# A change to a kernel

A Trainium2 kernel in raw Bass. Each change is traced through the code before it is run; then its result is given, and at the end why.

## The inputs

From the reference program:

~~~python
D_MODEL = 2048
BATCH = 1
SEQ = 256
DEPTH = 2
GLA_H = 4
GLA_DK = 64
GLA_DV = 128
GLA_GATE_RANK = 16
GLA_GATE_TAU = 16.0
GLA_CHUNK = 16
SSD_DINNER = 512
SSD_HD = 64
SSD_H = SSD_DINNER // SSD_HD
SSD_G = 2
SSD_N = 128
SSD_CONV = 4
SSD_CONV_DIM = SSD_DINNER + 2 * SSD_G * SSD_N
SSD_CHUNK = 64
MLA_H = 4
MLA_NOPE = 128
MLA_ROPE = 64
MLA_QK = MLA_NOPE + MLA_ROPE
MLA_V = 128
MLA_Q_LORA = 384
MLA_KV_LORA = 128
DIL_H = 4
DIL_HD = 128
DIL_CONFIGS = ((128, 1), (512, 4), (2048, 16))
DIL_MAX_W = 2048
Q_BLOCK = 128
ROPE_THETA = 10000.0
EPS = 1e-6
D_MIX = GLA_H * GLA_DV + SSD_DINNER + MLA_H * MLA_V + DIL_H * DIL_HD
IN_WIDTHS = (GLA_H * GLA_DV, SSD_DINNER, MLA_H * MLA_V, DIL_H * DIL_HD,
             GLA_H * GLA_DK, GLA_H * GLA_DK, GLA_H * GLA_DV, GLA_GATE_RANK,
             SSD_CONV_DIM, SSD_H,
             MLA_Q_LORA, MLA_KV_LORA, MLA_ROPE,
             DIL_H * DIL_HD, DIL_H * DIL_HD, DIL_H * DIL_HD)
N_IN = sum(IN_WIDTHS)
def setup_inputs(seed: int = 0) -> dict:
    key = jax.random.key(seed)
    ks = jax.random.split(key, 24)
    def nrm(k, shape, scale):
        return jax.random.normal(k, shape, jnp.float32) * scale
    def gain(k, n):
        return 1.0 + nrm(k, (DEPTH, n), 0.02)
    x = nrm(ks[0], (BATCH, SEQ, D_MODEL), 1.0)
    offs = jax.random.randint(ks[1], (BATCH, 1), 0, SEQ, dtype=jnp.int32)
    positions = offs + jnp.arange(SEQ, dtype=jnp.int32)[None, :]
    dt0 = jnp.exp(jax.random.uniform(ks[2], (DEPTH, SSD_H), jnp.float32, math.log(1e-3), math.log(1e-1)))
    return {
        'x': x,
        'positions': positions,
        'ln_g': gain(ks[3], D_MODEL),
        'w_in': nrm(ks[4], (DEPTH, D_MODEL, N_IN), D_MODEL ** -0.5),
        'w_out': nrm(ks[5], (DEPTH, D_MIX, D_MODEL), D_MIX ** -0.5),
        'gla_gate_w2': nrm(ks[6], (DEPTH, GLA_GATE_RANK, GLA_H * GLA_DK), GLA_GATE_RANK ** -0.5),
        'gla_gate_b': nrm(ks[7], (DEPTH, GLA_H * GLA_DK), 0.1),
        'gla_norm_g': gain(ks[8], GLA_DV),
        'ssd_conv_w': nrm(ks[9], (DEPTH, SSD_CONV, SSD_CONV_DIM), SSD_CONV ** -0.5),
        'ssd_conv_b': nrm(ks[10], (DEPTH, SSD_CONV_DIM), 0.02),
        'ssd_dt_bias': dt0 + jnp.log(-jnp.expm1(-dt0)),
        'ssd_A_log': jnp.log(jax.random.uniform(ks[11], (DEPTH, SSD_H), jnp.float32, 1.0, 16.0)),
        'ssd_D': 1.0 + nrm(ks[12], (DEPTH, SSD_H), 0.1),
        'ssd_norm_g': gain(ks[13], SSD_DINNER),
        'mla_q_norm_g': gain(ks[14], MLA_Q_LORA),
        'mla_kv_norm_g': gain(ks[15], MLA_KV_LORA),
        'mla_w_uq': nrm(ks[16], (DEPTH, MLA_Q_LORA, MLA_H * MLA_QK), MLA_Q_LORA ** -0.5),
        'mla_w_ukv': nrm(ks[17], (DEPTH, MLA_KV_LORA, MLA_H * (MLA_NOPE + MLA_V)), MLA_KV_LORA ** -0.5),
        'mla_q_head_g': gain(ks[18], MLA_QK),
        'mla_k_head_g': gain(ks[19], MLA_QK),
        'dil_q_g': gain(ks[20], DIL_HD),
        'dil_k_g': gain(ks[21], DIL_HD),
    }
def setup_inputs(seed=0):
    import zlib
    import numpy as np
    out = dict(_drawn_inputs(seed))
    spreads = {}
    factors = {'gla_gate_b': 3.525,
     'gla_norm_g': 7.82,
     'ssd_conv_b': 3.194,
     'ssd_norm_g': 4.186,
     'mla_q_norm_g': 8.0,
     'mla_kv_norm_g': 8.0,
     'mla_q_head_g': 8.0,
     'mla_k_head_g': 8.0,
     'dil_q_g': 8.0,
     'dil_k_g': 8.0}
    for name, (base, spread) in spreads.items():
        noise = np.random.default_rng([zlib.crc32(name.encode()), seed]).standard_normal(out[name].shape)
        drawn = base * np.exp(spread * noise) if base else spread * noise
        out[name] = jnp.asarray(drawn.astype(out[name].dtype))
    for name, factor in factors.items():
        out[name] = (out[name] * factor).astype(out[name].dtype)
    return out
~~~

## The kernel

This version passes the check below. Parts that the changes do not touch are left out, as marked.

~~~python
from contextlib import ExitStack
import numpy as np
import concourse.bass as bass
from concourse import mybir
ALU = mybir.AluOpType
ACT = mybir.ActivationFunctionType
AX = mybir.AxisListType
F32 = mybir.dt.float32
F32R = mybir.dt.float32r
U8 = mybir.dt.uint8
I32 = mybir.dt.int32
P = 128
S, D, DEPTH = 256, 2048, 2
T = S // P
KT = D // P
# ... lines 16 to 31 left out
GA, GB, GC, GD = range(4)
# ... lines 33 to 40 left out
WB = 512
NARROW = (3072, 384), (3456, 384), (3840, 344)
BLOCKS = [("u", N_GATE + c, WB) for c in (0, 1024, 1536, 2048, 512, 2560)]
# ... lines 44 to 50 left out
N_INB = len(BLOCKS)
OUT_BLOCK = {}
for _c in range(D // WB):
    OUT_BLOCK[len(BLOCKS)] = _c
    BLOCKS.append(("out", _c * WB, WB))
UK = 2
UPB = KT // UK
UNITS = len(BLOCKS) * UPB
U_OUT = N_INB * UPB
SLOTS = [[n] for n in range(48)]
for _n in range(48, 80, 4):
    SLOTS += [[_n], [_n + 1], [_n + 2, _n + 3]]
SLOTS += [[n] for n in range(80, UNITS + 8)]
assert len(SLOTS) == UNITS
UNIT_OF = {s: n for n, slots in enumerate(SLOTS) for s in slots}
N_SLOTS = len(UNIT_OF)
# ... lines 67 to 69 left out
for _, _, _w in BLOCKS:
    for _ in range(UPB):
        UNIT_AT.append(UNIT_AT[-1] + P * UK * _w)
PROJ = [("q", k, MLA_H * MLA_QK) for k in range(MLA_QL // P)] + [("kv", MLA_QL // P, MLA_H * (MLA_NOPE + MLA_V))]
# ... lines 74 to 81 stand in the diff
PER_LAYER = len(STREAM)
RAW, SPLIT = 4, 4
assert PER_LAYER % RAW == 0 and PER_LAYER % SPLIT == 0
PIECES = [[(0, 1), (1, 2)] + [(k, k + 2) for k in range(2, KT, 2)]] + [[(k, k + 4) for k in range(0, KT, 4)]] * (DEPTH - 1)
PIECE_BASE = [sum(map(len, PIECES[:l])) for l in range(DEPTH + 1)]
# ... lines 87 to 119 left out
def unit_order(w_in, w_out, w_uq, w_ukv):
    blocks = [
        (w_out if kind == "out" else w_in)[:, k0 * P:(k0 + UK) * P, c0:c0 + w]
        .reshape(DEPTH, UK, P, w).transpose(0, 2, 1, 3).reshape(DEPTH, -1)
        for kind, c0, w in BLOCKS for k0 in range(0, KT, UK)]
    return np.concatenate(blocks + [w_uq.reshape(DEPTH, -1), w_ukv.reshape(DEPTH, -1)], axis=1)
# ... lines 126 to 135 left out
PE_AT = {"gla lr": 19, "gla z": 21}
for _n in range(8):
    PE_AT[f"gla level {_n}"] = 26 + 2 * _n
PE_AT |= {"gla out": 45, "ssd cum": 50, "ssd gcol": 54, "ssd CB": 56,
# ... lines 140 to 147 stand in the diff
               "mla cT": ("dve", "mla cT"), "mla qT": ("act", "mla qT"), "mla kT": ("act", "mla kT"), "mla rT": ("act", "mla rT")}
LAST_READER |= {f"gla level {n}": ("dve", f"gla merge {n}") for n in range(1, 8)}
LAST_READER |= {f"mla {w} {t}": ("act", f"mla {w} {t}") for w in ("q", "kv") for t in range(2)}
for _m in ("mla", "dil"):
# ... lines 152 to 162 stand in the diff
CONSTS_LOAD = 10
ROWS_LOAD = [60, 61, 62, 63]
PARAMS_LOAD = [20, 4]
ORDER = {
    "pe":
        "gla lr, gla z, gla level 0, gla level 1, gla level 2, gla level 3, gla level 4, gla level 5, "
# ... lines 169 to 175 stand in the diff
        "ssd eA, ssd ln, conv 3 1, gla rs sum, conv 3 0, evac 5, ssd silu 1, "
        "mla crs sum, ssd gcol, ssd silu 0, evac 6, ssd exp 0, mla cT, ssd xD, ssd exp 1, mla q 0, evac 7, mla q 1, mla rs 0 sum, "
        "mla kv 0, mla kv 1, mla rs 1 sum, dil rs 0 sum, evac 8, dil rs 1 sum, mla qT, mla kT, evac 9, "
        "mla rT, mla P 0, ssd rs sum, mla PT 0, mla P 1, evac 10, mla PT 1, dil q, dil P 0, dil PT 0, "
        "evac 11, dil P 1, dil PT 1, yT 0, yT 1, yT 2, evac 12, yT 3",
    "dve":
        "pad, gla turn, gla dots, gla zero 0, gla zero 1, gla la, gla scan 0, gla scan 1, gla D 0, gla D 1, gla W 0, gla D 2, gla W 1, gla D 3, "
        "gla W 2, gla merge 1, gla D 4, gla W 3, gla merge 2, gla D 5, gla W 4, gla merge 3, gla D 6, gla W 5, "
        "gla merge 4, gla D 7, gla W 6, gla merge 5, gla W 7, gla merge 6, ssd turn, gla merge 7, ssd dt0, ssd dt, "
        "ssd la, conv 1 0, conv 1 1, gla o, conv 1 2, conv 1 3, conv 1 4, conv 1 5, ssd row, conv 0 0, conv 0 1, conv 0 2, "
        "conv 0 3, conv 0 4, conv 0 5, ssd CB, mla cn, ssd x squares, ssd E 0, mla cT, ssd E 1, ssd M 0, ssd xdt, ssd M 1, "
        "mla n 0 0, mla n 0 1, ssd yT, mla n 1 0, ssd y squares, mla n 1 1, mla rope products, mla rope, dil n 0 0, dil n 0 1, "
# ... lines 188 to 194 stand in the diff
}
ORDER = {e: names.split(", ") for e, names in ORDER.items()}
def build(nc, xT_d, x_d, pos_d, cols_d, w_d, params_d, gla_w2, gla_b,
          consts_d, masks_d, out_d):
    ctx = ExitStack()
    with ctx:
        def sb(name, shape, dt=F32):
            return ctx.enter_context(nc.sbuf_tensor(name, shape, dt))
        def sem(name):
            return ctx.enter_context(nc.semaphore(name))
        x = sb("x", [P, T, D])
        raw = sb("raw", [P, RAW, UK * WB])
        w_hi = sb("w_hi", [P, SPLIT, UK * WB], F32R)
        w_lo = sb("w_lo", [P, SPLIT, UK * WB], F32R)
        a_hi = sb("a_hi", [P, KT, S], F32R)
        a_lo = sb("a_lo", [P, KT, S], F32R)
# ... lines 211 to 221 left out
        param, at = {}, 0
# ... lines 223 to 235 left out
        def gain(l, k):
            return allp[:, l * KT + k:l * KT + k + 1]
# ... lines 238 to 246 left out
        ident = cst[:, C_ID:C_ID + P]
# ... lines 248 to 260 left out
        xT0 = u[:, 0, 0:KT * S].rearrange("p (k s) -> p k s", k=KT)
# ... lines 262 to 271 left out
        lt = two(A(3584, 512), 2)
        xc = two(A(4096, 8 * (S + 3)), 8)
        xdt = two(A(4096, 1024), 2)
# ... lines 275 to 281 stand in the diff
            SQUARES[f"y {_j}"] = A(_j * 1024, 1024), A(_j * 1024, 1024), _n
# ... lines 283 to 297 stand in the diff
        bsq = u[:, :, COL["cq"]:COL["cq"] + SSD_DI]
        def ssd_yT(f):
            return u[:, f // 2, COL["cq"] + f % 2 * S:COL["cq"] + (f % 2 + 1) * S]
# ... lines 301 to 307 left out
        Pb, PT = two(A(4096, 768), 2), two(A(4864, 768), 2)
# ... lines 309 to 325 left out
        pair = ctx.enter_context(nc.psum_tensor("pairs", [P, 2, 2, 512], F32))
        cols_in, small_in, consts_in, gate_in, params_in, out_written = (
            sem(k) for k in ("cols_in", "small_in", "consts_in", "gate_in", "params_in", "out_written"))
        XT_PARTS = ((0, 1), (1, 2), (2, 4), (4, 8), (8, 12), (12, 16))
# ... lines 330 to 333 left out
        squares_out_done, squares_in = ({name: sem(name.replace(" ", "_") + end) for name in SQUARES} for end in ("_squares_out", "_squares_in"))
        squares_d = {name: nc.dram_tensor(name.replace(" ", "_") + "_squares", (P, 4 * S), F32, kind="Internal").ap() for name in SQUARES}
# ... lines 336 to 344 left out
        def signal(e, name):
            assert ORDER[e][len(seen[e]) % len(ORDER[e])] == name, (e, name)
            seen[e].append(name)
            return stage[e], 1
        def reached(e, l):
            return lambda name: (stage[e], l * len(ORDER[e]) + ORDER[e].index(name) + 1)
# ... lines 351 to 357 left out
        def xT_load(engine, i):
            k0, k1 = XT_PARTS[i]
            engine.dma_start(xT0[:, k0:k1, :], xT_d[:, k0:k1, :]).then_inc(xT_in[i], 16)
# ... lines 361 to 367 left out
        def out_store(engine, i):
            c0, c1, t0, t1 = OUT_PARTS[i]
            engine.wait_ge(x_updated, updated(DEPTH - 1, 0) + i)
            engine.dma_start(out_d.rearrange("o (t p) n -> p (o t) n", p=P)[:, t0:t1, c0:c1], x[:, t0:t1, c0:c1]).then_inc(out_written, 16)
        @block.sync
        def _(sp):
            def side_loads(l, n):
# ... lines 375 to 381 left out
                if n == PARAMS_LOAD[l]:
                    if l:
                        sp.wait_ge(*reached("dve", l - 1)(f"y {GB}"))
# ... lines 385 to 390 left out
            sp.dma_start(raw[:, 0, 0:WB], weights(0, 0)[:, 0:WB]).then_inc(first_in, 16)
            for l in range(DEPTH):
                for g, n in enumerate(STREAM):
                    sp.wait_ge(split_done, l * PER_LAYER + g + 1)
                    if (l, n) == (0, 0):
                        sp.dma_start(raw[:, 0, WB:2 * WB], weights(l, n)[:, WB:2 * WB]).then_inc(weights_in[0], 16)
# ... lines 397 to 411 left out
        def _(pool):
# ... lines 413 to 447 left out
            def squares_out(l, name):
                pool.wait_ge(*reached("dve", l)(f"{name} squares"))
                pool.dma_start(squares_d[name], SQUARES[name][0]).then_inc(squares_out_done[name], 16)
            def squares_back(l, name):
                pool.wait_ge(squares_out_done[name], 16 * (l + 1))
                away, to = squares_d[name].rearrange("(i b) (f c) -> f b i c", b=32, f=4), SQUARES[name][1]
                for f in range(4):
                    pool.dma_start(to[32 * f:32 * f + 32].rearrange("b (i c) -> b i c", i=4), away[f]).then_inc(squares_in[name], 16)
            for l in range(DEPTH):
# ... lines 457 to 469 left out
                squares_out(l, "ssd x")
                squares_back(l, "ssd x")
# ... lines 472 to 475 left out
                squares_out(l, "ssd y")
                squares_back(l, "ssd y")
                squares_out(l, "dil q")
                rsqrt("ssd rs", brs, bss)
                squares_out(l, "dil k")
                squares_back(l, "dil q")
                squares_back(l, "dil k")
# ... lines 483 to 488 stand in the diff
            pe.sem_inc(unit_used, SPLIT)
            pe.wait_ge(warm, 1)
            for i in range(WARM):
                pe.matmul(pair[:, 0, 0, :], A(0, P), A(0, WB), start=True, stop=True)
            def xT(j, l):
                pe.wait_ge(x_updated, updated(l - 1, j))
                ps = pair[:, j % 2]
                for kk in range(4):
                    for t in range(T):
                        f = (4 * j + kk) * P
                        last = pe.transpose(ps[:, kk // 2, (kk % 2) * S + t * P:(kk % 2) * S + (t + 1) * P], x[:, t, f:f + P], ident)
                last.then_inc(x_turned, 1)
            for l in range(DEPTH):
                me, act, dve = reached("pe", l), reached("act", l), reached("dve", l)
                def unit(g, n):
                    b, k0 = n // UPB, n % UPB * UK
                    w = BLOCKS[b][2]
                    if k0 == 0:
                        if b >= 2 and b - 2 in OUT_BLOCK:
                            pe.wait_ge(x_updated, updated(l, OUT_BLOCK[b - 2]))
                        elif b >= 2:
                            pe.wait_ge(*act(f"evac {b - 2}"))
                        elif l:
                            pe.wait_ge(x_updated, updated(l - 1, D // WB - 2 + b))
# ... lines 513 to 515 left out
                    if U_OUT <= n < U_OUT + UPB and n % 2 == 0:
                        pe.wait_ge(*dve(f"yT {(n - U_OUT) // 2}"))
                    if (l, n) == (DEPTH - 1, UNITS - 1):
                        pe.wait_ge(split_done, l * PER_LAYER + g + 1 + RAW)
                        for t in range(T):
                            acc_t, tok = acc_ps[:, bank_of(l, b), t, 0:w], slice(t * P, (t + 1) * P)
                            for j in range(UK):
                                k = k0 + j
                                hi, lo = (m[:, g % SPLIT, j * w:(j + 1) * w] for m in (w_hi, w_lo))
# ... lines 525 to 529 left out
                    for j in range(UK):
                        k = k0 + j
                        hi, lo = (m[:, g % SPLIT, j * w:(j + 1) * w] for m in (w_hi, w_lo))
# ... lines 533 to 550 left out
                        for t in range(T):
                            pe.matmul(acc_t[t], a_hi[:, k, tok[t]], hi, start=k == 0, stop=False)
                            pe.matmul(acc_t[t], a_lo[:, k, tok[t]], hi, start=False, stop=False)
                    if not first:
                        pe.wait_ge(split_done, l * PER_LAYER + g + 1 + RAW)
                        for j in range(UK):
                            k = k0 + j
                            lo = w_lo[:, g % SPLIT, j * w:(j + 1) * w]
                            for t in range(T):
                                last = pe.matmul(acc_ps[:, bank_of(l, b), t, 0:w], a_hi[:, k, t * P:(t + 1) * P], lo, start=False, stop=k == KT - 1)
                    last.then_inc(unit_used, 1)
                jobs, now = [0], [0]
                def bank():
                    jobs[0] += 1
                    n = jobs[0]
                    assert PE_AT[JOBS[n - 1]] == now[0]
                    if n >= 3:
# ... lines 568 to 581 stand in the diff
                    ps = bank()
                    for t in range(T):
                        last = pe.transpose(ps[0:GLA_R, 0, t * P:(t + 1) * P], u[:, t, COL["alr"]:COL["alr"] + GLA_R], ident)
                    last.then_inc(*signal("pe", "gla lr"))
                def gla_z():
                    pe.wait_ge(*act("gla lr"))
                    pe.wait_ge(gate_in, (l + 1) * 16 * 2)
                    ps = bank()
# ... lines 590 to 592 left out
                def gla_level(n):
                    pe.wait_ge(*dve(f"gla W {n}"))
                    ps = bank()
                    W = two(Wl[n % 2], 2)
                    for p in range(2):
# ... lines 598 to 601 left out
                        else:
                            for t in range(T):
                                to = ps[:, 0, :].rearrange("p (r t a s) -> p r t a s", r=2, t=T, a=2)[:, :, t, p, :]
# ... lines 605 to 626 left out
                def ssd_gcol():
                    pe.wait_ge(*dve("ssd row"))
# ... lines 629 to 660 left out
                def projection(g, j):
# ... lines 662 to 671 left out
                    for half, c, t in parts:
                        to = token_banks[t][:, half, 0:c.stop - c.start]
# ... lines 674 to 676 left out
                    for half, c, t in parts:
                        to = token_banks[t][:, half, 0:c.stop - c.start]
# ... lines 679 to 686 left out
                def scores(m, i, kq, rope):
                    if rope:
                        pe.wait_ge(*act("mla rT"))
                    else:
                        pe.wait_ge(*act("dil q"))
                        pe.wait_ge(squares_in["dil k"], 16 * 4 * (l + 1))
# ... lines 693 to 706 left out
                def probs_T(m, i):
# ... lines 708 to 712 left out
                    last.then_inc(*signal("pe", f"{m} PT {i}"))
                def values(m, i, v):
                    pe.wait_ge(*act(f"{m} PT {i}"))
                    ps = bank()
                    for r in range(2):
                        h, c = 2 * i + r, slice(r * P, (r + 1) * P)
                        hv = slice(h * P, (h + 1) * P)
                        pe.matmul(ps[:, 0, c], PT[:, r, 0:P], v[:, 0, hv], start=True, stop=True)
                        pe.matmul(ps[:, 1, c], PT[:, r, P:2 * P], v[:, 0, hv], start=True, stop=False)
                        last = pe.matmul(ps[:, 1, c], PT[:, r, 2 * P:3 * P], v[:, 1, hv], start=False, stop=True)
                    last.then_inc(*signal("pe", f"{m} O {i}"))
# ... lines 724 to 731 left out
                run = {"gla lr": gla_lr, "gla z": gla_z,
                       "gla out": gla_out, "ssd cum": ssd_cum, "ssd gcol": ssd_gcol, "ssd CB": ssd_CB, "ssd Y": ssd_Y, "mla cT": mla_cT,
                       "mla qT": mla_qT, "mla kT": mla_kT, "mla rT": mla_rT}
                def stages(n):
                    for name in PE_AT:
# ... lines 737 to 745 stand in the diff
                        elif name.startswith("mla S"):
                            scores("mla", i, (mqT, mkT), True)
                        elif name.startswith("dil S"):
                            scores("dil", i, (dqT, dkT), False)
                        elif name.startswith("mla PT"):
                            probs_T("mla", i)
                        elif name.startswith("dil PT"):
                            probs_T("dil", i)
                        elif name.startswith("mla O"):
                            values("mla", i, mv)
                        elif name.startswith("dil O"):
                            values("dil", i, dv)
                for g, n in enumerate(STREAM):
                    if n >= UNITS:
                        projection(g, n - UNITS)
                        continue
                    unit(g, n)
                    if l and n == 2:
                        xT(3, l)
# ... lines 765 to 774 stand in the diff
        def slot(name, lag=3):
            return PE_AT[name] + lag
        @block.scalar
        def _(act_):
            A_ = act_.activation
# ... lines 780 to 782 left out
            def xT_hi(i, l):
                k0, k1 = PIECES[l][i]
                if l == 0:
# ... lines 786 to 798 stand in the diff
                def hi(g, n):
                    c = unit_columns(n)
                    if (l, n) == (0, 0):
                        xT_hi(0, 0)
                        act_.wait_ge(first_in, 16)
                        A_(w_hi[:, 0, 0:WB], raw[:, 0, 0:WB], ACT.Copy).then_inc(first_hi, 1)
                        xT_hi(1, 0)
                        act_.wait_ge(weights_in[0], 16)
                        A_(w_hi[:, 0, WB:c], raw[:, 0, WB:c], ACT.Copy).then_inc(hi_done, 1)
# ... lines 808 to 810 left out
                    A_(w_hi[:, g % SPLIT, 0:c], raw[:, g % RAW, 0:c], ACT.Copy).then_inc(hi_done, 1)
                def x_stats(t):
                    if l:
                        act_.wait_ge(x_updated, updated(l - 1, D // WB - 1))
                    else:
                        for c in (2 * t, 2 * t + 1):
                            act_.wait_ge(x_in[c], 16)
                    square = A_(u[:, 1, t * D:(t + 1) * D], x[:, t, :], ACT.Square, scale=D ** -0.5, accum_out=xss[:, t:t + 1])
# ... lines 819 to 828 stand in the diff
                    kind, c0, w = BLOCKS[b]
                    act_.wait_ge(*used(l, (b + 1) * UPB - 1))
                    if b == 0:
                        act_.wait_ge(*pool("x rs"))
                        act_.wait_ge(*me("x rs sum"))
                    if kind == "u":
                        for t in range(T):
                            last = A_(u[:, t, c0 - N_GATE:c0 - N_GATE + w], acc_ps[:, bank_of(l, b), t, 0:w], ACT.Copy, scale=xrs[:, t:t + 1])
                    else:
                        g = GATE_ORDER.index(GATE_BLOCK[b])
                        act_.wait_ge(*(used(l, UNITS + len(PROJ) - 1) if g == 0 else dve(f"gated {GB}" if g == 1 else f"y {GATE_ORDER[g - 1]}")))
                        for t in range(T):
                            last = A_(gate[:, t, :], acc_ps[:, bank_of(l, b), t, :], ACT.Silu, scale=xrs[:, t:t + 1])
# ... lines 842 to 844 left out
                def gla_lr():
                    act_.wait_ge(*pe("gla lr"))
                    act_.wait_ge(*dve("pad"))
                    A_(alrT[0:GLA_R, :], pair_of("gla lr")[0:GLA_R, 0, 0:S], ACT.Copy).then_inc(*signal("act", "gla lr"))
                def gla_z():
                    act_.wait_ge(*pe("gla z"))
                    A_(lt, two(pair_of("gla z")[:, 0, :], 2), ACT.Abs).then_inc(*signal("act", "gla abs"))
                    act_.wait_ge(*me("gla abs"))
                    A_(lt, lt, ACT.Exp, scale=-1.0).then_inc(*signal("act", "gla exp"))
                    act_.wait_ge(*me("gla exp"))
                    A_(lt, lt, ACT.Ln, bias=1.0).then_inc(*signal("act", "gla ln"))
                def gla_E(n):
                    B = P >> n
# ... lines 858 to 860 left out
                    A_(v[:, :, B:2 * B], v[:, :, B:2 * B], ACT.Exp, bias=log_scale, scale=1.0 / GLA_TAU).then_inc(*signal("act", f"gla E {n}"))
                def gla_cross():
                    act_.wait_ge(*pe("gla level 0"))
                    A_(cross.rearrange("p r a q -> p r (a q)"), pair_of("gla level 0")[:, :, 0:256], ACT.Copy).then_inc(*signal("act", "gla cross"))
# ... lines 865 to 873 left out
                def conv_tap3(i):
                    act_.wait_ge(*dve("ssd turn"))
# ... lines 876 to 879 left out
                def sincos():
                    act_.wait_ge(setup["pool"], 3)
                    A_(sc[:, :, :, :].rearrange("p a t d -> p (a t d)"), angle[:, :], ACT.Sin).then_inc(setup["act"], 1)
                def ssd_silu(i):
                    act_.wait_ge(*dve(f"conv {i} 5"))
                    A_(conv4[i], conv4[i], ACT.Silu).then_inc(*signal("act", f"ssd silu {i}"))
                def ssd_dt():
                    act_.wait_ge(*dve("ssd dt0"))
                    A_(dta, dtv, ACT.Abs).then_inc(*signal("act", "ssd abs"))
                    act_.wait_ge(*me("ssd abs"))
                    A_(dta, dta, ACT.Exp, scale=-1.0).then_inc(*signal("act", "ssd exp"))
                    A_(eA, param["alog"], ACT.Exp).then_inc(*signal("act", "ssd eA"))
                    act_.wait_ge(*me("ssd eA"))
                    A_(dta, dta, ACT.Ln, bias=1.0).then_inc(*signal("act", "ssd ln"))
                def ssd_gcol():
                    act_.wait_ge(*pe("ssd gcol"))
                    A_(gcol, pair_of("ssd gcol")[:, 0, 0:16], ACT.Copy).then_inc(*signal("act", "ssd gcol"))
                def ssd_row_out():
                    act_.wait_ge(*dve("ssd row"))
                    act_.dma_start(row_d, cum_row[0:SSD_H, :]).then_inc(row_out, 16)
                def ssd_exp(g):
                    act_.wait_ge(*dve(f"ssd E {g}"))
                    A_(M[g][:, :, :], M[g][:, :, :], ACT.Exp).then_inc(*signal("act", f"ssd exp {g}"))
# ... lines 903 to 921 left out
                def mla_cT():
                    act_.wait_ge(*pe("mla cT"))
                    act_.wait_ge(*me("mla crs sum"))
                    A_(cT_hi[:, :, :], pair_of("mla cT").rearrange("p b (k s) -> p (b k) s", k=2), ACT.Copy).then_inc(*signal("act", "mla cT"))
                def mla_q(t):
                    act_.wait_ge(*used(l, UNITS + MLA_QL // P - 1))
                    A_(u[:, t, 0:768], pair_of(f"mla q {t}").rearrange("p b c -> p (b c)")[:, 0:768], ACT.Copy).then_inc(*signal("act", f"mla q {t}"))
                def mla_kv(t):
                    act_.wait_ge(*used(l, UNITS + len(PROJ) - 1))
# ... lines 931 to 933 left out
                    A_(mv[:, t, :].rearrange("p (h c) -> p h c", h=4), ps[:, :, P:2 * P], ACT.Copy).then_inc(*signal("act", f"mla kv {t}"))
# ... lines 935 to 947 left out
                def heads_T(name, dst):
                    act_.wait_ge(*pe(name))
                    A_(dst, pair_of(name).rearrange("p b (k s) -> p (b k) s", k=2), ACT.Copy).then_inc(*signal("act", name))
                def dil_q():
                    act_.wait_ge(squares_in["dil q"], 16 * 4 * (l + 1))
                    squares = SQUARES["dil q"][1].rearrange("p (i c a) -> p i c a", i=4, a=32)
                    A_(fold.rearrange("p (c i a) -> p i c a", i=4, a=32), squares, ACT.Copy).then_inc(*signal("act", "dil q"))
# ... lines 955 to 962 left out
                def probs_T(m, i):
                    act_.wait_ge(*pe(f"{m} PT {i}"))
                    A_(PT[:, :, :], pair_of(f"{m} PT {i}")[:, :, 0:384], ACT.Copy).then_inc(*signal("act", f"{m} PT {i}"))
                for place, n in enumerate(STREAM):
# ... lines 967 to 973 left out
                    for n in SLOTS[n]:
# ... lines 975 to 1044 left out
                        for m in ("mla", "dil"):
                            for i in range(2):
                                if n == slot(f"{m} S {i}"):
                                    probs(m, i)
                                if n == slot(f"{m} PT {i}"):
# ... lines 1050 to 1054 left out
                        if l + 1 < DEPTH and n == N_SLOTS - 3:
# ... lines 1056 to 1058 left out
        def _(v):
            v.memset(A(0, WB), 0.0).then_inc(warm, 1)
            v.sem_inc(split_done, RAW)
            v.wait_ge(cols_in, 16)
            def xT_lo(i, l):
# ... lines 1064 to 1071 stand in the diff
                rows = rows.rearrange("p t (k f b) -> p t k f b", f=4, b=32)
                for i in parts:
                    for f in range(4):
                        last = v.transpose(to[32 * f:32 * f + 32, :, :, i, :], rows[32 * i:32 * i + 32, :, :, f, :])
                return last
            def turn_squares(to, rows):
                to = to.rearrange("p (f k t a) -> p t k f a", f=4, k=4, t=T)
                for t in range(T):
                    last = v.transpose(to[:, t], rows[:, t].rearrange("p k (f b) -> p k f b", f=4))
                return last
            def x_update(c, bank, units, tiles=slice(0, T)):
                v.wait_ge(*units)
                part = x[:, tiles, c * WB:(c + 1) * WB]
                v.tensor_tensor(part, part, acc_ps[:, bank, tiles], ALU.add).then_inc(x_updated, 1)
            for l in range(DEPTH):
                pe, act, me, pool = reached("pe", l), reached("act", l), reached("dve", l), reached("pool", l)
# ... lines 1088 to 1092 left out
                def lo(g, n):
                    c = unit_columns(n)
                    if (l, n) == (0, 0):
                        v.wait_ge(first_hi, 1)
                        TT(w_lo[:, 0, 0:WB], raw[:, 0, 0:WB], w_hi[:, 0, 0:WB].bitcast(F32), ALU.subtract).then_inc(first_lo, 1)
# ... lines 1098 to 1100 left out
                        TT(w_lo[:, 0, WB:c], raw[:, 0, WB:c], w_hi[:, 0, WB:c].bitcast(F32), ALU.subtract).then_inc(split_done, 1)
                        return
                    v.wait_ge(hi_done, l * PER_LAYER + g + 1)
                    TT(w_lo[:, g % SPLIT, 0:c], raw[:, g % RAW, 0:c], w_hi[:, g % SPLIT, 0:c].bitcast(F32), ALU.subtract).then_inc(split_done, 1)
                def yT(j):
                    v.wait_ge(*act(f"yT {j}"))
                    TT(y_split(a_lo, j), y_columns(j), y_split(a_hi, j).bitcast(F32), ALU.subtract).then_inc(*sig(f"yT {j}"))
                def gated(g):
                    b = [k for k in GATE_BLOCK if GATE_BLOCK[k] == g][0]
                    v.wait_ge(*act(f"evac {b}"))
                    if g == GB:
                        v.wait_ge(squares_in["ssd y"], 16 * 4 * (l + 1))
                        TT(by_f(o[:, GB].rearrange("p t c -> p (t c)")), SQUARES["ssd y"][1].rearrange("p (f c b) -> p f c b", f=4, b=32),
                           by_f(gate.rearrange("p t c -> p (t c)")), ALU.mult).then_inc(*sig(f"gated {g}"))
                        return
                    v.wait_ge(*me({GA: "gla o", GC: "mla O 1", GD: "dil O 1"}[g]))
                    TT(o[:, g], o[:, g], gate, ALU.mult).then_inc(*sig(f"y {g}"))
                def y_squares(j):
                    v.wait_ge(*me(f"y {j}"))
                    v.wait_ge(*pe("mla S 1"))
                    turn_squares(SQUARES[f"y {j}"][0], o[:, j].rearrange("p t (k c) -> p t k c", k=4)).then_inc(*sig(f"y {j} squares"))
                def head_squares(name, i):
                    v.wait_ge(*me("dil rope 1"))
                    turn_squares(SQUARES[name][0], dqk[:, :, 4 * i:4 * i + 4]).then_inc(*sig(f"{name} squares"))
                def gla_la():
# ... lines 1126 to 1128 left out
                    STT(la, two(pair_of("gla z")[:, 0, :], 2), 0.0, lt, ALU.min, ALU.subtract).then_inc(*sig("gla la"))
# ... lines 1130 to 1133 left out
                def ssd_row():
                    v.wait_ge(*pe("ssd cum"))
                    v.tensor_tensor_scan(out=cum_row[0:SSD_H, :], data0=one_row(SSD_H), data1=pair_of("ssd cum")[0:SSD_H, 0, 0:S],
                                         initial=0.0, op0=ALU.mult, op1=ALU.add).then_inc(*sig("ssd row"))
                def gla_D(n):
                    B = P >> n
# ... lines 1140 to 1145 left out
                    TT(Dl[n % 2].rearrange("p (n s) -> p n s", s=2 * B), g, ref, ALU.subtract).then_inc(*sig(f"gla D {n}"))
                def gla_W(n):
                    B = P >> n
# ... lines 1149 to 1152 left out
                    if n < 2:
                        v.wait_ge(*me("gla turn"))
# ... lines 1155 to 1160 left out
                    else:
                        for r in range(2):
                            rows = slice(64 * r, 64 * r + 64)
                            for p in range(2):
                                blocks = slice(p * (S // (2 * B)), (p + 1) * (S // (2 * B)))
                                to = Ql[n % 2][rows, r, :, p, :]
                                if B < 64:
                                    to = to.rearrange("p t (n s) -> p t n s", s=B)
# ... lines 1169 to 1174 left out
                def gla_turn(i):
                    v.wait_ge(*act("evac 0"))
                    last = turn(o[:, 2].rearrange("p t c -> p (t c)").rearrange("p (k s) -> p k s", k=4), u[:, :, 0:WB], (i,))
                    if i == 3:
                        last.then_inc(*sig("gla turn"))
# ... lines 1180 to 1193 left out
                def gla_merge(n):
# ... lines 1195 to 1197 left out
                    B = P >> n
                    mask = lmask[:, n].unsqueeze(1).to_broadcast([P, 8, P])
                    to, mask = (k.rearrange("p c (n s) -> p c n s", s=2 * B)[:, :, :, B:] for k in (acc8, mask))
                    ps = pair_of(f"gla level {n}")[:, 0, :].rearrange("p (c n s) -> p c n s", c=8, s=B)
                    v.copy_predicated(to, mask, ps).then_inc(*sig(f"gla merge {n}"))
# ... lines 1203 to 1210 left out
                def ssd_turn(i, j):
# ... lines 1212 to 1214 left out
                    if (i, j) == (1, 3):
                        last.then_inc(*sig("ssd turn"))
# ... lines 1217 to 1220 left out
                def ssd_la():
# ... lines 1222 to 1224 left out
                    STT(two(las, 2), two(dts, 2), -1.0, eA.unsqueeze(1).to_broadcast([P, 2, 8]), ALU.mult, ALU.mult).then_inc(*sig("ssd la"))
# ... lines 1226 to 1234 left out
                def feature_squares(to, tile):
                    to = to.rearrange("p (i t k b) -> p k t i b", i=4, t=T, k=4)
# ... lines 1237 to 1239 left out
                def ssd_x_squares():
                    v.wait_ge(*act("ssd silu 0"))
                    feature_squares(SQUARES["ssd x"][0], conv).then_inc(*sig("ssd x squares"))
                def ssd_xdt():
                    v.wait_ge(squares_in["ssd x"], 16 * 4 * (l + 1))
                    to = xdt.rearrange("p t (k e f b) -> p e f (t k) b", k=4, e=2, f=2)
# ... lines 1246 to 1250 left out
                def ssd_CB():
                    v.wait_ge(*pe("ssd CB"))
                    mk = cst[:, C_TRI:C_TRI + 384].unsqueeze(1).to_broadcast([P, 2, 384])
                    TT(CBm, pair_of("ssd CB")[:, :, 0:384], mk, ALU.mult).then_inc(*sig("ssd CB"))
# ... lines 1255 to 1264 left out
                def ssd_M(g):
                    v.wait_ge(*act(f"ssd exp {g}"))
                    v.wait_ge(*me("ssd CB"))
                    TT(M[g][:, :, :], M[g][:, :, :], CBm[:, g, :].unsqueeze(1).to_broadcast([P, 4, 384]), ALU.mult).then_inc(*sig(f"ssd M {g}"))
                def ssd_add():
                    v.wait_ge(*pe("ssd Y"))
                    v.wait_ge(*act("ssd xD"))
                    TT(bsq, bsq, pair_of("ssd Y"), ALU.add).then_inc(*sig("ssd yT"))
                def ssd_y_squares():
                    v.wait_ge(*me("ssd yT"))
                    feature_squares(SQUARES["ssd y"][0], ssd_yT).then_inc(*sig("ssd y squares"))
# ... lines 1276 to 1289 left out
                def mla_cT():
                    v.wait_ge(*act("mla cT"))
                    TT(cT_lo[:, :, :], pair_of("mla cT").rearrange("p b (k s) -> p (b k) s", k=2), cT_hi[:, :, :].bitcast(F32), ALU.subtract).then_inc(*sig("mla cT"))
# ... lines 1293 to 1300 left out
                def rope_products(name, after, x1, x2, tmp, nh, hd, step):
# ... lines 1302 to 1307 left out
                    TT(tmp[3], x1, s, ALU.mult).then_inc(*sig(name + " products"))
# ... lines 1309 to 1312 left out
                def smax(m, i):
# ... lines 1314 to 1316 left out
                    if i:
                        v.wait_ge(*pe(f"{m} PT {i - 1}"))
# ... lines 1319 to 1328 left out
                    TS(nm, mx, -SC[m], None, ALU.mult).then_inc(*sig(f"{m} nmax {i}"))
# ... lines 1330 to 1337 left out
                def out_heads(m, i):
# ... lines 1339 to 1342 left out
                    if (m, i) != ("mla", 0):
                        v.wait_ge(*me(f"{m} O 0" if i else "mla O 1"))
                    v.reciprocal(ri, sm[i]).then_inc(*sig(f"{m} ri {i}"))
                    v.wait_ge(*me(f"{m} ri {i}"))
                    v.wait_ge(*pe(f"{m} O {i}"))
                    ps = pair_of(f"{m} O {i}")
                    g = GC if m == "mla" else GD
                    for t in range(T):
                        for r in range(2):
                            h, j = 2 * i + r, 2 * r + t
                            last = TS(o[:, g, t, h * P:(h + 1) * P], ps[:, t, r * P:(r + 1) * P], ri[:, j:j + 1], None, ALU.mult)
                    last.then_inc(*sig(f"{m} O {i}"))
                for place, n in enumerate(STREAM):
                    lo(place, n)
                    if n >= UNITS:
                        continue
# ... lines 1359 to 1362 left out
                    for n in SLOTS[n]:
                        if n == 7:
                            pad()
                        for j in range(4):
                            if n == Y_SPLIT[j]:
# ... lines 1368 to 1375 stand in the diff
                            x_update(OUT_BLOCK[b], bank_of(l, b), used(l, (b + 1) * UPB - 1))
                        if 14 < n < 19:
                            gla_turn(n - 15)
# ... lines 1379 to 1455 left out
                        for m in ("mla", "dil"):
                            for i in range(2):
# ... lines 1458 to 1460 left out
                                        taps(i)
                                if n == slot(f"{m} O {i}"):
                                    out_heads(m, i)
# ... lines 1464 to 1470 stand in the diff
                            head_squares("dil q", 0)
                        if n == SQUARES["dil k"][2]:
                            head_squares("dil k", 1)
                        if n == 96:
                            ssd_norm()
# ... lines 1476 to 1488 stand in the diff
            v.wait_ge(last_tile, 1)
            v.tensor_tensor(x[:, 0, c:], x[:, 0, c:], acc_ps[:, 1, 0], ALU.add).then_inc(x_updated, 1)
            v.wait_ge(*used(DEPTH - 1, UNITS - 1))
            for i in range(2):
                h = slice(i * WB // 2, (i + 1) * WB // 2)
                part = x[:, 1, c + h.start:c + h.stop]
                v.tensor_tensor(part, part, acc_ps[:, 1, 1, h], ALU.add).then_inc(x_updated, 1)
# ... lines 1496 to 1501 left out
    inputs = {n: np.asarray(a) for n, a in inputs.items()}
# ... lines 1503 to 1517 left out
~~~

## The check

Each version is built for the chip and then run in the instruction-level simulator with its race detector on. The run must end, and the outputs must be finite and agree with the reference within bounds. A version can fail by a data race, a semaphore race, a deadlock, NaN or inf, wrong values, a read of memory that it has not written, or a refusal by the build. The simulator fills memory that was never written with NaN and refuses most reads of bytes that still belong to an earlier tile.

## Change 1, to the kernel above

~~~diff
--- before.py
+++ after.py
@@ -74,8 +74,10 @@
 for _, _, _w in PROJ:
     UNIT_AT.append(UNIT_AT[-1] + P * _w)
 Q_AT, KV_AT = 68, 72
+TAIL = UPB - 2
+FIRST_OUT = [U_OUT + b * UPB + k for k0, k1 in ((0, TAIL), (TAIL, UPB)) for b in range(2) for k in range(k0, k1)]
 STREAM = []
-for _n in range(UNITS):
+for _n in [*range(U_OUT), *FIRST_OUT, *range(U_OUT + 2 * UPB, UNITS)]:
     STREAM.append(_n)
     STREAM += [UNITS + j for j, (_which, _, _) in enumerate(PROJ) if _n == UNIT_OF[{"q": Q_AT, "kv": KV_AT}[_which]]]
 PLACE = {_n: _g for _g, _n in enumerate(STREAM)}
@@ -140,8 +142,7 @@
           "mla cT": 64, "mla q 0": Q_AT, "mla q 1": Q_AT, "mla kv 0": KV_AT,
           "mla kv 1": KV_AT, "ssd Y": 76, "mla qT": 85, "mla kT": 86, "mla rT": 87, "mla S 0": 89, "mla PT 0": 92,
           "mla S 1": 93, "mla O 0": 94, "mla PT 1": 96, "mla O 1": 98, "dil S 0": 99,
-          "dil PT 0": 102, "dil S 1": 103, "dil O 0": 104, "dil PT 1": 106, "dil O 1": 108,
-          "yT 3": 114}
+          "dil PT 0": 102, "dil S 1": 103, "dil O 0": 104, "dil PT 1": 106, "dil O 1": 108}
 LAST_READER = {"gla lr": ("act", "gla lr"), "gla z": ("dve", "gla la"),
                "gla level 0": ("act", "gla cross"), "gla out": ("dve", "gla o"),
                "ssd cum": ("dve", "ssd row"), "ssd gcol": ("act", "ssd gcol"), "ssd CB": ("dve", "ssd CB"), "ssd Y": ("dve", "ssd yT"),
@@ -152,11 +153,11 @@
     for _i in range(2):
         LAST_READER |= {f"{_m} S {_i}": ("dve", f"{_m} max {_i}"), f"{_m} PT {_i}": ("act", f"{_m} PT {_i}"),
                         f"{_m} O {_i}": ("dve", f"{_m} O {_i}")}
-LAST_READER |= {f"yT {_j}": ("dve", f"yT {_j}") for _j in range(4)}
 JOBS = list(PE_AT)
-Y_TURN = {1: 97, 0: 100, 2: 107}
-Y_SPLIT = [110, 112, 114, 117]
-X_NEXT = {N_SLOTS - 21: 0, N_SLOTS - 13: 1, N_SLOTS - 5: 2}
+Y_TURN = {1: 97, 0: 100, 2: 107, 3: 115}
+Y_SPLIT = [110, 112, 114, 125]
+X_NEXT = {N_SLOTS - 15: 0, N_SLOTS - 13: 1, N_SLOTS - 5: 2}
+X_UPDATE = {N_SLOTS - 16: N_INB, N_SLOTS - 14: N_INB + 1, N_SLOTS - 6: N_INB + 2}
 EVAC_AT = {SLOTS[(b + 1) * UPB + 2][0]: b for b in range(1, N_INB)} | {14: 0}
 X_LOAD = [6, 7, 8, 9]
 X_STATS = [12, 13]
@@ -169,7 +170,7 @@
         "gla level 6, gla level 7, gla out, ssd cum, ssd gcol, ssd CB, "
         "mla cT, ssd Y, mla qT, mla kT, mla rT, "
         "mla S 0, mla PT 0, mla S 1, mla O 0, mla PT 1, mla O 1, dil S 0, dil PT 0, dil S 1, dil O 0, "
-        "dil PT 1, dil O 1, yT 3",
+        "dil PT 1, dil O 1",
     "act":
         "x rs sum, evac 0, evac 1, gla lr, gla abs, gla exp, gla ln, evac 2, gla E 0, gla E 1, "
         "gla E 2, gla cross, gla E 3, gla E 4, evac 3, gla E 5, gla E 6, gla E 7, evac 4, ssd abs, ssd exp, "
@@ -188,7 +189,7 @@
         "dil n 1 0, dil n 1 1, dil rope 0 products, dil rope 0, dil rope 1 products, dil rope 1, gated 1, mla max 0, "
         "mla nmax 0, dil q squares, dil k squares, mla max 1, mla nmax 1, y 1, mla ri 0, mla O 0, y 1 squares, y 0, y 0 squares, mla ri 1, mla O 1, dil max 0, "
         "dil nmax 0, dil P 0, dil max 1, dil nmax 1, dil P 1, dil ri 0, dil O 0, y 2, y 2 squares, yT 0, dil ri 1, dil O 1, yT 1, "
-        "yT 2, y 3, yT 3, x turn 0, x turn 1, x turn 2",
+        "yT 2, y 3, y 3 squares, yT 3, x 0 squares, x 1 squares, x 2 squares",
     "pool":
         "x rs mean, x rs, gla rs mean, gla rs, mla crs mean, mla crs, mla rs 0 mean, mla rs 0, mla rs 1 mean, "
         "mla rs 1, dil rs 0 mean, dil rs 0, dil rs 1 mean, dil rs 1, ssd rs mean, ssd rs",
@@ -275,7 +276,6 @@
         CBm = two(A(256, 768), 2)
         M = [two(A(a, 1536), 4) for a in (6168, 1536)]
         rows = o[:, 2:4].rearrange("p g t c -> p (g t c)").rearrange("p (h s) -> p h s", h=SSD_H)
-        xturned = [u[:, 0, j * 1024:(j + 1) * 1024].rearrange("p (k s) -> p k s", k=4) for j in range(3)]
         SQUARES = {}
         SQUARES["ssd x"] = A(3072, 1024), A(3072, 1024), 62
         for _j, _n in Y_TURN.items():
@@ -283,15 +283,15 @@
         SQUARES["ssd y"] = A(4096, 1024), A(4096, 1024), 81
         SQUARES["dil q"] = A(5632, 1024), A(5632, 1024), 92
         SQUARES["dil k"] = A(6656, 1024), A(6656, 1024), 93
+        for _j, _n in zip(X_NEXT.values(), X_NEXT):
+            SQUARES[f"x {_j}"] = (u[:, 0, _j * 1024:(_j + 1) * 1024],) * 2 + (_n,)
         def by_f(row):
             return row.rearrange("p (k f b) -> p f k b", f=4, b=32)
         def y_split(m, j):
             part = m[:, 4 * j:4 * j + 4, :]
-            return part.rearrange("p k (t i a) -> p i (k t) a", t=T, i=4) if j in Y_TURN else part
+            return part.rearrange("p k (t i a) -> p i (k t) a", t=T, i=4)
         def y_columns(j):
-            if j in Y_TURN:
-                return SQUARES[f"y {j}"][1].rearrange("p (i c a) -> p i c a", i=4, a=32)
-            return pair_of(f"yT {j}").rearrange("p b (k s) -> p (b k) s", k=2)
+            return SQUARES[f"y {j}"][1].rearrange("p (i c a) -> p i c a", i=4, a=32)
         def conv(f):
             return u[:, f // 4, COL["xbc"] + (f % 4) * S:COL["xbc"] + (f % 4 + 1) * S]
         conv4 = [u[:, t, COL["xbc"]:COL["xbc"] + 4 * S] for t in range(2)]
@@ -483,6 +483,12 @@
                 for name in ("y 1", "y 0", "y 2"):
                     squares_out(l, name)
                     squares_back(l, name)
+                squares_out(l, "y 3")
+                squares_back(l, "y 3")
+                if l + 1 < DEPTH:
+                    for j in range(3):
+                        squares_out(l, f"x {j}")
+                        squares_back(l, f"x {j}")
                 pool.wait_ge(*reached("dve", l)("yT 3"))
         @block.tensor
         def _(pe):
@@ -568,14 +574,6 @@
                         e, done = LAST_READER[JOBS[n - 3]]
                         pe.wait_ge(*{"act": act, "dve": dve}[e](done))
                     return pair[:, n % 2]
-                def yT(j):
-                    pe.wait_ge(*dve(f"y {j}"))
-                    ps = bank()
-                    for kk in range(4):
-                        for t in range(T):
-                            f = kk * P
-                            last = pe.transpose(ps[:, kk // 2, (kk % 2) * S + t * P:(kk % 2) * S + (t + 1) * P], o[:, j, t, f:f + P], ident)
-                    last.then_inc(*signal("pe", f"yT {j}"))
                 def gla_lr():
                     pe.wait_ge(*act("evac 1"))
                     pe.wait_ge(consts_in, 16 * 2)
@@ -737,9 +735,7 @@
                         if PE_AT[name] != n:
                             continue
                         i = int(name[-1]) if name[-1].isdigit() else None
-                        if name.startswith("yT"):
-                            yT(i)
-                        elif name in run:
+                        if name in run:
                             run[name]()
                         elif name.startswith("gla level"):
                             gla_level(i)
@@ -765,10 +761,12 @@
                     for n in SLOTS[n]:
                         now[0] = n
                         stages(n)
+        def tokens(row):
+            return row.rearrange("p (t i a) -> p t i a", t=T, i=4)
         def turned(j, k):
             if j < len(X_NEXT):
-                return xturned[j][:, k % 4, :]
-            return pair[:, j % 2].rearrange("p b (k s) -> p (b k) s", k=2)[:, k % 4, :]
+                return SQUARES[f"x {j}"][1].rearrange("p (i k t a) -> p k t i a", i=4, k=4, t=T)[:, k % 4]
+            return tokens(pair[:, j % 2].rearrange("p b (k s) -> p (b k) s", k=2)[:, k % 4, :])
         SC = {"mla": MLA_QK ** -0.5, "dil": DIL_HD ** -0.5}
         def pair_of(name):
             return pair[:, (JOBS.index(name) + 1) % 2]
@@ -786,13 +784,13 @@
                     act_.wait_ge(xT_in[[c[0] <= k0 < c[1] for c in XT_PARTS].index(True)], 16)
                 else:
                     if i < len(X_NEXT):
-                        act_.wait_ge(*reached("dve", l - 1)(f"x turn {i}"))
+                        act_.wait_ge(squares_in[f"x {i}"], 16 * 4 * l)
                     else:
                         act_.wait_ge(x_turned, 1)
                     act_.wait_ge(*used(l - 1, UNITS - UPB + k1 // UK - 1))
                 for k in range(k0, k1):
-                    part = xT0[:, k, :] if l == 0 else turned(i, k)
-                    last = A_(a_hi[:, k, :], part, ACT.Copy, scale=gain(l, k))
+                    part = tokens(xT0[:, k, :]) if l == 0 else turned(i, k)
+                    last = A_(tokens(a_hi[:, k, :]), part, ACT.Copy, scale=gain(l, k))
                 last.then_inc(x_hi, 1)
             for l in range(DEPTH):
                 pe, me, dve, pool = reached("pe", l), reached("act", l), reached("dve", l), reached("pool", l)
@@ -819,10 +817,7 @@
                     if t == T - 1:
                         square.then_inc(*signal("act", "x rs sum"))
                 def yT(j):
-                    if j in Y_TURN:
-                        act_.wait_ge(squares_in[f"y {j}"], 16 * 4 * (l + 1))
-                    else:
-                        act_.wait_ge(*pe(f"yT {j}"))
+                    act_.wait_ge(squares_in[f"y {j}"], 16 * 4 * (l + 1))
                     act_.wait_ge(*used(l, (N_INB - 1) * UPB + 2 * j + 1))
                     A_(y_split(a_hi, j), y_columns(j), ACT.Copy).then_inc(*signal("act", f"yT {j}"))
                 def evac(b):
@@ -1064,8 +1059,8 @@
                 k0, k1 = PIECES[l][i]
                 v.wait_ge(x_hi, PIECE_BASE[l] + i + 1)
                 for k in range(k0, k1):
-                    part = xT0[:, k, :] if l == 0 else turned(i, k)
-                    last = v.scalar_tensor_tensor(a_lo[:, k, :], part, gain(l, k), a_hi[:, k, :].bitcast(F32), ALU.mult, ALU.subtract)
+                    part = tokens(xT0[:, k, :]) if l == 0 else turned(i, k)
+                    last = v.scalar_tensor_tensor(tokens(a_lo[:, k, :]), part, gain(l, k), tokens(a_hi[:, k, :]).bitcast(F32), ALU.mult, ALU.subtract)
                 last.then_inc(x_lo, 1)
             def turn(to, rows, parts=range(4)):
                 to = to.rearrange("p k (t i a) -> p t k i a", t=T, i=4)
@@ -1368,8 +1363,8 @@
                                 yT(j)
                         if l and n == 1:
                             x_update(3, bank_of(l - 1, len(BLOCKS) - 1), used(l - 1, UNITS - 1))
-                        if UNIT_OF[n] % UPB == 2 and UNIT_OF[n] // UPB - 1 in OUT_BLOCK:
-                            b = UNIT_OF[n] // UPB - 1
+                        if n in X_UPDATE:
+                            b = X_UPDATE[n]
                             if l == 0 and b == N_INB:
                                 for c in range(4):
                                     v.wait_ge(x_in[c], 16)
@@ -1464,7 +1459,7 @@
                         if l + 1 < DEPTH and n in X_NEXT:
                             j = X_NEXT[n]
                             v.wait_ge(x_updated, updated(l, j))
-                            turn(xturned[j], x[:, :, j * WB:(j + 1) * WB]).then_inc(*sig(f"x turn {j}"))
+                            turn_squares(SQUARES[f"x {j}"][0], x[:, :, j * WB:(j + 1) * WB].rearrange("p t (k c) -> p t k c", k=4)).then_inc(*sig(f"x {j} squares"))
                         if n == 91:
                             gated(GB)
                         if n == SQUARES["dil q"][2]:
@@ -1476,13 +1471,14 @@
                         if n == 99:
                             gated(GA)
                         for j in Y_TURN:
-                            if n == Y_TURN[j] and j != GC:
+                            if n == Y_TURN[j] and j not in (GC, GD):
                                 y_squares(j)
                         if n == 107:
                             gated(GC)
                             y_squares(GC)
                         if n == 115:
                             gated(GD)
+                            y_squares(GD)
                         if l + 1 < DEPTH and n == N_SLOTS - 3:
                             xT_lo(0, l + 1)
             c = D - WB
~~~

### Trace

1. The hunks in order:
 - `TAIL`, `FIRST_OUT`, `STREAM`: order of the first two out blocks.
 - `PE_AT`, `LAST_READER`: job `yT 3` removed.
 - `Y_TURN`, `Y_SPLIT`, `X_NEXT`, `X_UPDATE`: slots 115, 125, 129/131/139, 128/130/138.
 - `ORDER`: PE loses `yT 3`; DVE gains `y 3 squares` and renames the `x turn` names to `x 0..2 squares`.
 - `SQUARES`: adds `y 3` = `A(3072, 1024)` and `x 0..2` = `u[:, 0, 0:3072]`, with semaphores and DRAM tensors. `y_split` and `y_columns` have one form.
 - Pool: four further out/back pairs.
 - PE: `yT` gone.
 - `tokens`/`turned`: new views in `xT_hi` and `xT_lo`.
 - Act: `yT` and `xT_hi` wait on `squares_in`.
 - DVE: `x_update` trigger, x squares, `y_squares(GD)`.

2. Numbers. `UPB` = 16/2 = 8. The names run to `evac 12`, so `N_INB` = 13, `U_OUT` = 104, with 17 blocks and `UNITS` = 136. `SLOTS` gives 48 + 24 + 64 = 136 entries, and `N_SLOTS` = 144. From slot 80 on, the unit is slot − 8.

3. Stream. `TAIL` = 6, so `FIRST_OUT` is 104..109, 112..117, 110, 111, 118, 119, then 120..135. That is 16 distinct units and none is lost, so `PER_LAYER` holds. Slots are visited 112..117, 120..125, 118, 119, 126, 127, 128... Ring indices use place `g`, so the splits follow the stream.

4. Does any unit read `a_hi` before its split? The wait `dve(f"yT {(n - U_OUT) // 2}")` sits on units 104, 106, 108 and 110. Units 104..109 cover k 0..11, needing yT 0..2. Units 112..117 cover the same k, after those waits. Unit 110 waits for yT 3 and comes before 111, 118 and 119, which read k 12..15. Every read of part 3 is behind the wait.

5. Do two open accumulations collide? Blocks 13 and 14 are open together. `pair` takes four 2 KiB banks (two pairs), and `acc_ps` is indexed by bank and t. The body of `bank_of` is left out, but block b waits only for block b−2's evacuation, so neighbouring blocks have different banks. Unit 112 waits for `evac 12`; block 13 does not share its bank. The Trainium skill's PSUM page says that a `first_mm` clears bits only in its own 2 KiB bank, so block 14's start leaves block 13's partial sums intact.

6. Are the updates late enough and not circular? Slot 128 (unit 120) updates block 13 on `used(l, 111)`; 111 is earlier in the stream. Slot 130 updates block 14 on unit 119, and slot 138 updates block 15 on unit 127. PE unit 120 waits for `updated(l, 0)`, posted by DVE after `lo` of unit 120. That split needs the ring slot of the place four earlier, unit 110, so PE has already passed it. Unit 128 waits for update 1, made at unit 122. No cycle. The count order stays 0, 1, 2, 3.

7. Signal order on DVE. Slot 114 gives yT 2; slot 115 gives `gated(GD)` = y 3, then `y 3 squares`; the `Y_TURN` loop excludes GD, so there is no double call. Slot 125 gives yT 3; slots 129, 131 and 139 give x 0, 1, 2 squares. This equals the new `ORDER`. Act has evac 12 at slot 114 and yT 3 afterwards; the act call line is left out, but act's order string is unchanged and `Y_SPLIT[3]` only moved later.

8. Can yT 3 deadlock? Act waits for `squares_in["y 3"]` at 64·(l+1). Pool issues four DMAs of 16 per layer after `squares_out_done` reaches 16·(l+1), itself after DVE's `y 3 squares`. That follows y 3, which needs evac 12 and `dil O 1`. PE job `dil O 1` is at slot 108. Nothing in this chain needs unit 110 or the DVE yT 3. Pool reaches the y 3 pair before any x pair, so it is not held behind a later event. The chain closes.

9. Is `A(3072, 1024)` free at slot 115? It meets `ssd x`, `lt` and whatever the left-out lines put there. `Pb`/`PT` start at 4096, y 2 ends at 3072, and dil q/k start at 5632. Any attention operand there is finished: y 3 waits `me("dil O 1")`, which waits for PE's last dil job. For the next layer, act's `lt` write waits for PE's `gla z`, later than PE's wait on DVE yT 3 at unit 110. DVE waits for act's yT 3 too. Both readers are ordered before reuse.

10. Is the x area free for DMA? `u[:, 0, 0:3072]` is the range of the old `xturned`, now written later (slot 129, not 123) behind update 0. Pool reads it out, waits for all 16, then writes it back. The DMA page of the Trainium skill says only the full increment shows that the data landed. Act waits for `16 * 4 * l` = 64 with l = 1, which is all four back copies; DVE's `xT_lo` waits for `x_hi`, posted after act's wait. The next layer's evac 0 waits for unit 7, by which PE has consumed all k splits.

11. Layout of x. `turn_squares` puts x[t·128+32i+a, k·128+32f+b] at partition 32i+b, columns (f k t a). The back copy takes `(i b) (f c) -> f b i c` to partition 32f+b, columns (i k t a). `turned` reads `(i k t a) -> k t i a` at `k % 4`, giving [t, i, a]. `tokens` splits the 256 tokens as (t i a) with strides 128, 32, 1. They agree element for element, also for `xT0` and for `pair` at j = 3. For y, `(i c a)` with c = (k t) matches `p i (k t) a`; o[:, 3] feeds it as for the other groups.

12. Operand legality. The new ScalarE and STT operands have three free dims (t, i, a) and partitions only in dim 0. The source strides are 32, 256, 1. The skill lists the three-tensor form as three 3-D patterns, and `yT` uses TT with three free dims. STT reads one PSUM tensor at most (j = 3); `a_hi` is SBUF. The back DMA steps partitions only in dim 0 on its SBUF side.

13. PE bank rotation without job yT 3. Job 1 of the next layer takes `pair[:, 1]` and job 2 takes `pair[:, 0]` without a wait. The last jobs of the layer are dil PT 1, whose act reader `values` waited for, and dil O 1, whose DVE reader precedes yT 3, waited for by unit 110. `xT(3, l)` waits for update 3 of the previous layer, later still. `x_hi` reads of `pair[:, 1]` are tied to the k 12..15 splits used by block 0, before slot 19. `pair_of` and `bank()` both use positions in `JOBS`, so parity agrees.

14. Next-layer a_hi writes. `xT_hi(0, 1)` at the end of layer 0 waits for unit 129, after 110 and 118 in the stream. Its x 0 data came at slot 129 and needs only pool. Pool then waits for x 2 squares at slot 139, which waits for DVE's own update at 138. Pool's yT 3 wait is already met. No cycle. `squares_in` for x is raised in layer 0 only, and waited on once at 64. Eight semaphores are added, four names times two; the full total cannot be formed, but it is a small growth.

15. Weighing. No fault was met. The riskiest new access is the DMA back into `u[:, 0, 0:3072]` read by `xT_hi`; `act_.wait_ge(squares_in[f"x {i}"], 16 * 4 * l)` closes it. The remaining doubt is in left-out arena names around `A(3072)` and the left-out act schedule. The forecast is a pass.

Verdict before the run: it passes the check (chance of passing: 86 in 100).

### Result

The version was refused by the build.

~~~text
AssertionError: scalar_tensor_tensor: in0 lowers to [[8368, 128], [32, 2], [256, 4], [1, 32]], which has 3 free dimensions of more than one element; the compiler back end takes at most two besides the partition dimension (contiguous dimensions merge: slice or rearrange the operand so that they do, or issue one scalar_tensor_tensor per outer index) (the compiler back end: "ScalarTensorTensor instruction requires 2D or 3D inputs")
  line 1511, in kernel: build(nc, *args)
  line 1053, in build: @block.vector
  line 1483, in _: xT_lo(0, l + 1)
  line 1063, in xT_lo: last = v.scalar_tensor_tensor(tokens(a_lo[:, k, :]), part, gain(l, k), tokens(a_hi[:, k, :]).bitcast(F32), ALU.mult, ALU.subtract)
~~~

## Trying a fix

The build refuses `in0` of the `scalar_tensor_tensor` in `xT_lo`: `[32, 2], [256, 4], [1, 32]` are three free dimensions, and two are allowed. The call is `xT_lo(0, l + 1)`. In layer 1 `turned(0, k)` reads columns stored as `(i k t a)`, so t steps 32, i steps 4·2·32 = 256 and a steps 1. In the order t, i, a nothing merges. The new `turned` line sets it off; the old `xturned[j][:, k % 4, :]` was one run. Layer 0 and j = 3 merge to 256 tokens. A repair that keeps `scalar_tensor_tensor` must give at most two free dimensions per instruction. The order i, t, a would merge the source but split `a_lo` in three, so one instruction per t is needed. ScalarE's same view was not refused, and `dil_q` already uses three dimensions there; no other printed STT takes `turned`.

~~~diff
--- before.py
+++ after.py
@@ -1061,5 +1061,6 @@
                 for k in range(k0, k1):
                     part = tokens(xT0[:, k, :]) if l == 0 else turned(i, k)
-                    last = v.scalar_tensor_tensor(tokens(a_lo[:, k, :]), part, gain(l, k), tokens(a_hi[:, k, :]).bitcast(F32), ALU.mult, ALU.subtract)
+                    for t in range(T):
+                        last = v.scalar_tensor_tensor(tokens(a_lo[:, k, :])[:, t], part[:, t], gain(l, k), tokens(a_hi[:, k, :])[:, t].bitcast(F32), ALU.mult, ALU.subtract)
                 last.then_inc(x_lo, 1)
             def turn(to, rows, parts=range(4)):
~~~

With t fixed, `in0` has i at 256 by 4 and a at 1 by 32, and the two `a` operands merge to 128 tokens. All tokens are still covered, and `x_lo` is still raised once per piece, on the last instruction of the in-order engine. No storage or semaphore is added. The risk left is a fault behind the refusal: the reuse of `A(3072, 1024)`, or schedule lines left out on ScalarE. The printed waits appear to order both. Chance of passing: 84 in 100.

The patched version passed the check.

The run confirms that one instruction per t passes the build and that no second fault stood behind the refusal in the check; the patched version was not run on a chip. The patch cures the fault and undoes no part of the change. "so one instruction per t is needed" is too strong: one per i also leaves two free dims. The cost is a second instruction per k in layer 0 and for j = 3, where one sufficed.

## Why change 1 failed

The message decides the case: `scalar_tensor_tensor` takes at most two free dims after contiguous dims merge. Before the change the same call read `xT0[:, k, :]`, `xturned[j][:, k % 4, :]` or a row of `pair`, and wrote a row of `a_lo`. Each was one contiguous run of 256 tokens, so the limit was never met.

On a chip. The build refuses this version, so no program exists and nothing reaches a chip.

The trace in hindsight. Step 12 went wrong. It had the right strides, "The source strides are 32, 256, 1", then passed them on "The skill lists the three-tensor form as three 3-D patterns, and `yT` uses TT with three free dims". The name `s3s3d3_tt` does not say that 3-D means three free dims, and the message's "2D or 3D inputs" counts the partition dim. The `yT` instruction is a `tensor_tensor`, so what it accepts does not carry over to `scalar_tensor_tensor`. The comparison that was needed is with the printed STT calls: the old `xT_lo` had contiguous operands, and the calls that write `la` and `las`, whose views are written with two free dims. None supported a third. Merging was not computed either; it would have singled out `turned(i, k)` for i < 3 as the one operand at risk.

The layout in step 11 holds: the patched version keeps it and the values agree. Step 15's "No fault was met" falls with step 12.

To carry over. When a change gives an operand of `scalar_tensor_tensor` a new view, merge contiguous dims and count what is left: at most two free dims of more than one element are accepted. A `tensor_tensor` with three free dims is no evidence for it.
